# A change to a kernel

A Trainium2 kernel in raw Bass. Each change is traced through the code before it is run; then its result is given, and at the end why.

## The inputs

From the reference program:

~~~python
D_MODEL = 1024
BATCH = 1
SEQ = 1024
DEPTH = 2
CHUNK = 64
Q_BLOCK = 128
F32 = jnp.float32
HEAD_DIM = 64
N_HEADS_SB = 8
N_HEADS_FOX = 8
FORGET_BIAS = 3.0
N_HEADS_DSA = 16
DSA_LATENT = 192
DSA_ROPE = 64
DSA_KEY_DIM = DSA_ROPE + DSA_LATENT
DSA_V_HEAD = 64
IDX_HEADS = 16
IDX_DIM = 64
IDX_TOPK = 256
IDX_SCALE = (IDX_HEADS * IDX_DIM) ** -0.5
ROPE_THETA = 500000.0
D_FF = 2816
CONV_WIDTH = 3
LN_EPS = 1e-5
ALPHA = (2 * DEPTH) ** 0.25
BETA = (8 * DEPTH) ** -0.25
W_IN_AB = 3 * (N_HEADS_SB + N_HEADS_FOX) * HEAD_DIM + N_HEADS_FOX
W_IN_C = N_HEADS_DSA * DSA_KEY_DIM + DSA_ROPE + DSA_LATENT + IDX_HEADS * IDX_DIM + IDX_DIM + IDX_HEADS
kernel_name = 'hybrid_stickbreak_fox_dsa_convffn'
_drawn_inputs = setup_inputs
def setup_inputs(seed: int = 0) -> dict:
    key = jax.random.key(seed)
    ks = jax.random.split(key, 32)
    nrm = lambda k, shape, scale: jax.random.normal(k, shape, F32) * scale
    offsets = jax.random.randint(ks[1], (BATCH, 1), 0, 4096, dtype=jnp.int32)
    positions = (offsets + jnp.arange(SEQ, dtype=jnp.int32)[None, :]).astype(jnp.int32)
    inp = {'x': nrm(ks[0], (BATCH, SEQ, D_MODEL), 1.0), 'positions': positions}
    d_in = D_MODEL ** -0.5
    inp['l0_w_in'] = nrm(ks[2], (D_MODEL, W_IN_AB), d_in)
    inp['l0_b_f'] = FORGET_BIAS + nrm(ks[3], (N_HEADS_FOX,), 0.1)
    inp['l0_w_o'] = nrm(ks[4], (D_MODEL, D_MODEL), d_in * BETA)
    inp['l0_ln1_g'] = 1.0 + nrm(ks[5], (D_MODEL,), 0.02)
    inp['l0_ln1_b'] = nrm(ks[6], (D_MODEL,), 0.02)
    inp['l0_w_up'] = nrm(ks[7], (D_MODEL, 2 * D_FF), d_in)
    inp['l0_conv_w'] = nrm(ks[8], (CONV_WIDTH, D_FF), CONV_WIDTH ** -0.5)
    inp['l0_conv_b'] = nrm(ks[9], (D_FF,), 0.02)
    inp['l0_w_down'] = nrm(ks[10], (D_FF, D_MODEL), D_FF ** -0.5 * BETA)
    inp['l0_ln2_g'] = 1.0 + nrm(ks[11], (D_MODEL,), 0.02)
    inp['l0_ln2_b'] = nrm(ks[12], (D_MODEL,), 0.02)
    inp['l1_w_in'] = nrm(ks[13], (D_MODEL, W_IN_C), d_in)
    inp['l1_w_uv'] = nrm(ks[14], (N_HEADS_DSA, DSA_LATENT, DSA_V_HEAD), DSA_LATENT ** -0.5)
    inp['l1_w_o'] = nrm(ks[15], (N_HEADS_DSA * DSA_V_HEAD, D_MODEL), (N_HEADS_DSA * DSA_V_HEAD) ** -0.5 * BETA)
    inp['l1_ln1_g'] = 1.0 + nrm(ks[16], (D_MODEL,), 0.02)
    inp['l1_ln1_b'] = nrm(ks[17], (D_MODEL,), 0.02)
    inp['l1_w_up'] = nrm(ks[18], (D_MODEL, 2 * D_FF), d_in)
    inp['l1_conv_w'] = nrm(ks[19], (CONV_WIDTH, D_FF), CONV_WIDTH ** -0.5)
    inp['l1_conv_b'] = nrm(ks[20], (D_FF,), 0.02)
    inp['l1_w_down'] = nrm(ks[21], (D_FF, D_MODEL), D_FF ** -0.5 * BETA)
    inp['l1_ln2_g'] = 1.0 + nrm(ks[22], (D_MODEL,), 0.02)
    inp['l1_ln2_b'] = nrm(ks[23], (D_MODEL,), 0.02)
    return inp
def setup_inputs(seed=0):
    import zlib
    import numpy as np
    out = dict(_drawn_inputs(seed))
    spreads = {}
    factors = {'l0_b_f': 64.0,
     'l0_conv_b': 8.0,
     'l0_ln2_g': 2.688,
     'l1_ln1_g': 2.785,
     'l1_ln1_b': 2.782,
     'l1_conv_b': 8.0,
     'l1_ln2_g': 7.971,
     'l1_ln2_b': 8.211}
    for name, (base, spread) in spreads.items():
        noise = np.random.default_rng([zlib.crc32(name.encode()), seed]).standard_normal(out[name].shape)
        drawn = base * np.exp(spread * noise) if base else spread * noise
        out[name] = __import__('jax').numpy.asarray(drawn.astype(out[name].dtype))
    for name, factor in factors.items():
        out[name] = (out[name] * factor).astype(out[name].dtype)
    return out
~~~

## The kernel

This version passes the check below. Parts that the changes do not touch are left out, as marked.

~~~python
import numpy as np
from contextlib import ExitStack
import concourse.bass as bass
from concourse import mybir
F32 = mybir.dt.float32
BF16 = mybir.dt.bfloat16
I32 = mybir.dt.int32
ALU = mybir.AluOpType
ACT = mybir.ActivationFunctionType
AX = mybir.AxisListType
P = 128
D_MODEL = 1024
SEQ = 1024
DEPTH = 2
KT = D_MODEL // P
TB = SEQ // P
HALF = SEQ // 2
CHUNK = 64
HEAD_DIM = 64
N_SB = 8
N_FOX = 8
N_PAIRS = (N_SB + N_FOX) // 2
N_DSA = 16
LATENT = 192
ROPE = 64
# ... lines 26 to 30 left out
SB_SCALE = float(HEAD_DIM) ** -0.5
# ... lines 32 to 43 left out
BLOCKS = LATE_BLOCKS + EARLY_BLOCKS
GROUP = TB // 2
STEPS = 16
# ... lines 47 to 57 left out
def trailing(pair, slot, kind, prev, lag, after_turn=None):
# ... lines 59 to 65 left out
def wait_if(eng, semaphore, value):
    if not isinstance(value, int) or value > 0:
        eng.wait_ge(semaphore, value)
def wait_apart(eng, always, *waits):
    values = [(s, v if isinstance(v, int) else eng.to_reg(v)) for s, v in waits]
    eng.wait_ge(*always)
    for s, v in values:
        wait_if(eng, s, v)
# ... lines 74 to 76 left out
        self.base, self.used_base = dict(uses), dict(used)
        self.order, self.per_iter = [], {s: 0 for s in range(SLOTS)}
        for slot, _ in pieces:
# ... lines 80 to 88 left out
        slot = self.slot(n)
        return self.base[slot] + i * self.per_iter[slot] + self.order[n]
    def used(self, n, i):
        slot = self.slot(n)
        return self.used_base[slot] + i * self.per_iter[slot] + self.order[n]
def program(nc, t_in, out):
    with ExitStack() as ctx:
        start = (nc.sbuf_base + 63) // 64 * 64
        KB = 1024
        limit = nc.sbuf_usable_end - start
        def sb(name, shape, dt, at):
# ... lines 100 to 102 left out
        class Room:
            def __init__(self, at):
                self.at = at
            def __call__(self, name, shape, dt):
                t = sb(name, shape, dt, self.at)
                self.at += (int(np.prod(shape[1:])) * (2 if dt == BF16 else 4) + 31) // 32 * 32
                return t
        layer_sems = []
        def sem(name):
            layer_sems.append(nc.alloc_semaphore(name))
            return layer_sems[-1]
# ... lines 114 to 138 left out
        res_at = wroom.at
        x_res = wroom("x_res", [P, TB, D_MODEL], F32)
        arena = wroom.at
        ps = ctx.enter_context(nc.psum_tensor("ps", [P, 8, 512], F32))
# ... lines 143 to 151 left out
        feed_qkv = Feed(uses, used, lambda n, i: t_in["l0_qkv"][3 * i + n], [(0, 1024), (1, 1024), (2, 1024)],
                        N_PAIRS, counted=False)
# ... lines 154 to 171 left out
        def load_piece(sp, feed, n, i):
            slot, cols = feed.pieces[n]
            sp.wait_ge(w_split[slot], feed.use(n, i))
            sp.dma_start(w_stage[slot][:, 0:cols], feed.dram(n, i)).then_inc(w_loaded[slot], 16)
# ... lines 176 to 187 left out
        def split_piece(pool, feed, n, i):
            slot, cols = feed.pieces[n]
# ... lines 190 to 194 left out
            pool.tensor_tensor(w_lo[slot][:, 0:cols], w_stage[slot][:, 0:cols], w_hi[slot][:, 0:cols],
                               ALU.subtract).then_inc(w_split[slot], 1)
# ... lines 197 to 220 left out
        def row_product(pe, feed, n, bank, act_hi, act_lo, b, k, tiles):
            slot = feed.slot(n)
            rows = slice(b * P, (b + 1) * P)
# ... lines 224 to 238 left out
        def product_part(pe, feed, n, h, ks):
            slot, bank = feed.slot(n), 2 * n
# ... lines 241 to 248 left out
        def run_phases(*phases):
            with nc.Block() as block:
                @block.sync
                def _(sp):
# ... lines 253 to 255 left out
                def _(pool):
# ... lines 257 to 259 left out
                def _(pe):
# ... lines 261 to 263 left out
                def _(act):
# ... lines 265 to 267 left out
                def _(dve):
                    for p in phases:
                        p["vector"](dve)
        room = Room(arena)
        xt_f = room("xt_f", [P, KT, SEQ], F32)
        rope_rows = room("rope_rows", [P, 4], F32)
        wf_f = room("wf_f", [P, KT, 8], F32)
        wf_hi = room("wf_hi", [P, KT, 8], BF16)
        wf_lo = room("wf_lo", [P, KT, 8], BF16)
# ... lines 277 to 289 stand in the diff
        s_const = sem("const_step")
# ... lines 291 to 297 stand in the diff
        pi_b = float(np.floor(rest * 2 ** 17) / 2 ** 17)
        pi_c = float(np.float32(rest - pi_b))
        magic = 1.5 * 2 ** 23
# ... lines 301 to 307 left out
        def start_scalar(act):
# ... lines 309 to 312 left out
            for k in range(KT):
                act.wait_ge(s_xt[k], 16)
                act.activation(xt_hi[:, k, :], xt_f[:, k, :], ACT.Copy).then_inc(s_xh, 1)
# ... lines 316 to 325 left out
        def start_gpsimd(pool):
            steps = 0
            def done(ins):
                nonlocal steps
                steps += 1
                ins.then_inc(s_const, 1)
            done(pool.memset(ident[:, :], 0.0))
# ... lines 333 to 342 stand in the diff
            done(pool.affine_select(out=mask_strict[:, :], in_=mask_strict[:, :], compare_op=ALU.is_gt,
# ... lines 344 to 354 stand in the diff
            pool.tensor_tensor(wf_lo[:, :, :], wf_f[:, :, :], wf_hi[:, :, :], ALU.subtract).then_inc(s_wfl, 1)
            split_piece(pool, feed_qkv, 0, 0)
            split_piece(pool, feed_qkv, 1, 0)
            split_piece(pool, feed_qkv, 2, 0)
        def start_tensor(pe):
            pe.wait_ge(s_wfl, 1)
            for k in range(KT):
                pe.wait_ge(s_xl, k + 1)
                for h in range(2):
                    for m, (w, a) in enumerate(((wf_hi, xt_hi), (wf_hi, xt_lo), (wf_lo, xt_hi))):
                        mm = pe.matmul(ps[0:8, h, :], w[:, k, :], a[:, k, h * HALF:(h + 1) * HALF],
# ... lines 366 to 371 stand in the diff
            rotary_angles(dve, 0)
            gstep = 0
            def gthen(ins):
                nonlocal gstep
                gstep += 1
                ins.then_inc(s_gdve, 1)
                dve.wait_ge(s_gdve, gstep)
            dve.wait_ge(s_gact, 1)
# ... lines 380 to 393 stand in the diff
        prob = [low(f"prob{b}", [P, SEQ], F32) for b in range(2)]
        assert low.at <= arena
        room = Room(arena)
        mix_hi = room("mix_hi", [P, KT, SEQ], BF16)
        mix_lo = room("mix_lo", [P, KT, SEQ], BF16)
# ... lines 399 to 408 stand in the diff
            ("pos_f", "angle", "turns", "rope_c", "rope_s")]
        pt_hi = [room("pt_hi0", [P, TB, 512], BF16), room("pt_hi1", [P, TB // 2, 512], BF16)]
        pt_lo = [room("pt_lo0", [P, TB, 512], BF16), room("pt_lo1", [P, TB // 2, 512], BF16)]
        s_qk = sem("scores_ready")
        s_sfree = sem("score_bank_read")
        s_r, s_ab, s_e, s_ln, s_sc, s_sub = [sem(n) for n in
            ("relu_ready", "abs_ready", "exp_ready", "log1p_ready", "suffix_ready", "exponent_ready")]
        s_mx, s_nm, s_ri = sem("max_ready"), sem("neg_max_ready"), sem("inverse_ready")
        s_ph = sem("prob_hi_written")
# ... lines 418 to 424 stand in the diff
        def proj_half(pe, e, pair, units):
            n, bank = e // 2, proj_bank(e, pair)
            first = isinstance(pair, int) and pair == 0
            for u in units:
# ... lines 429 to 433 left out
                if e < 4:
                    h = e % 2
                    wh, wl = w_hi[n][:, u * P:(u + 1) * P], w_lo[n][:, u * P:(u + 1) * P]
                    for m, (w, a) in enumerate(((wh, xt_hi), (wh, xt_lo), (wl, xt_hi))):
                        mm = pe.matmul(ps[:, bank, :], w, a[:, u, h * HALF:(h + 1) * HALF],
# ... lines 439 to 448 left out
        def proj_slot(pe, slot, pair):
            for e, slots in enumerate(half_slots):
                if slot in slots:
                    at, of = slots.index(slot), len(slots)
                    proj_half(pe, e, pair, range((8 * at + of - 1) // of, (8 * at + 8 + of - 1) // of))
        def proj_ends(slot, pair, project, first):
            if slot == 0 and not first:
                return [(5, pair)]
            return [(e, pair + 1) for e, slots in enumerate(half_slots) if project and slots[-1] + 1 == slot]
        def proj_dst(e, pair):
            if e < 4:
                hi, lo = ((nq_hi, nq_lo), (nk_hi, nk_lo))[e // 2]
                cols = slice(e % 2 * HALF, (e % 2 + 1) * HALF)
                return hi[:, cols], lo[:, cols], ps[:, proj_bank(e, pair), :]
            hv = e - 4
            return (nv_hi[:, 4 * hv:4 * hv + 4, :], nv_lo[:, 4 * hv:4 * hv + 4, :],
                    ps[:, proj_bank(e, pair), :].rearrange("p (b n) -> p b n", b=4))
        def proj_evac_hi(act, e, pair):
# ... lines 467 to 473 stand in the diff
        def proj_evac_lo(dve, e, pair):
            hi, lo, src = proj_dst(e, pair)
            dve.wait_ge(s_pjh, 6 * pair + e + 1)
            dve.tensor_tensor(lo, src, hi, ALU.subtract).then_inc(s_pjl, 1)
        def make_current_qk(dve, hh, pair):
            wait_if(dve, s_qk, STEPS * (pair - 1) + 8 * (hh + 1))
            dve.wait_ge(s_pjl, 6 * pair + 4)
# ... lines 481 to 494 stand in the diff
                return [(at, 0, i + 1)]
            return [(at, 0, 4), (at + 1, 4, i - 3)]
        def group_end(t):
            return t % 8 // 4 if t % 4 == 3 else None
        class Turning:
            def __init__(self, tag, prob, parts, pt_hi, pt_lo, group_done):
                self.prob, self.parts = prob, parts
                self.pt_hi, self.pt_lo, self.group_done = pt_hi, pt_lo, group_done
                self.made = sem(f"{tag}_turned")
                self.hi = sem(f"{tag}_turned_hi")
                self.lo = sem(f"{tag}_turned_lo")
                assert BATCHES % 2 == 0
            def turn(self, pe, pair, t, weights, ready, in_parts):
                pe.wait_ge(weights, ready)
                for n, j0, m in batch_list(t):
                    wait_if(pe, self.lo, BATCHES * pair + n - 1)
                    for j in range(m):
                        dst, cols = ps[:, 5 + n % 2, j * P:(j + 1) * P], slice((j0 + j) * P, (j0 + j + 1) * P)
# ... lines 513 to 518 left out
            def views(self, t, n, j0, m):
                g, qs = t % 8 // 4, query_block(t) % 4 * P
                src = ps[:, 5 + n % 2, 0:m * P].rearrange("p (b n) -> p b n", b=m)
                return self.pt_hi[g][:, j0:j0 + m, qs:qs + P], self.pt_lo[g][:, j0:j0 + m, qs:qs + P], src
            def write_hi(self, act, pair, t):
                for n, j0, m in batch_list(t):
                    hi, _, src = self.views(t, n, j0, m)
# ... lines 526 to 528 left out
                    act.activation(hi, src, ACT.Copy).then_inc(self.hi, 1)
            def write_lo(self, dve, pair, t):
                for n, j0, m in batch_list(t):
                    hi, lo, src = self.views(t, n, j0, m)
                    dve.wait_ge(self.hi, BATCHES * pair + n + 1)
                    dve.tensor_tensor(lo, src, hi, ALU.subtract).then_inc(self.lo, 1)
# ... lines 535 to 537 left out
        parts0 = [[sb(f"prob_{n}{b}", [P, SEQ], BF16, z_at[b] + 2 * KB * a) for a, n in enumerate(("hi", "lo"))]
                  for b in range(4)]
        turning = Turning("att0", prob, parts0, pt_hi, pt_lo, s_pv)
        def slots_of(kind, prev, last):
            return range(STEPS if kind else TURN_LAG[prev] + last)
        def group_in(slot, after_turn, pair, kind, prev):
            k, p, t = trailing(pair, slot, kind, prev, None, after_turn)
            if not k or group_end(t) is None:
                return None
            return p, 2 * (t // 8) + group_end(t)
        def pair_tensor(pe, pair, kind, prev, project):
            for slot in slots_of(kind, prev, 5):
# ... lines 550 to 560 stand in the diff
                        bank = ps[:, 2 * (t % 2) + c // 512, :]
# ... lines 562 to 573 stand in the diff
                    mm.then_inc(s_qk, 1)
                    if project:
                        proj_slot(pe, slot, pair + 1)
                for part, cuts in enumerate((((0, 3), (0, 1)), ((3, TB), (1, TB // 2)))):
                    found = group_in(slot, 2 + part, pair, kind, prev)
                    if not found:
                        continue
                    p, group = found
                    hh, g = group // 2, group % 2
                    if g == 0 and part == 0:
# ... lines 584 to 597 stand in the diff
                    opening_product(pe, slot, 1, feed_o0, mix_hi, mix_lo, (s_ol, 4 * (N_PAIRS - 1)),
                                    (s_sfree, STEPS * N_PAIRS))
                kind_then, p, t = trailing(pair, slot, kind, prev, None, 0)
                if prev is None and kind_then and t == 0:
                    pe.wait_ge(s_pjl, 6)
                if kind_then == "sb":
                    turning.turn(pe, p, t, s_wsb, STEPS * p + t + 1, False)
                elif kind_then == "fox":
# ... lines 606 to 613 stand in the diff
                t, n = slot, (query_block(slot) + 1) * P
                for e, p in proj_ends(slot, pair, project, prev is None) if kind else ():
                    proj_evac_hi(act, e, p)
                turned, p, at = trailing(pair, slot, kind, prev, None, 1)
                if turned:
                    if prev is None and at == 0:
                        act.wait_ge(s_tabst, 64)
                    turning.write_hi(act, p, at)
# ... lines 622 to 630 stand in the diff
                    act.activation(score_z[t % 4][:, 0:n], banks(2 * (t % 2))[:, 0:n], ACT.Copy,
                                   scale=SB_SCALE).then_inc(s_sfree, 1)
                two_back, p2, t2 = trailing(pair, slot, kind, prev, 2)
                n2 = (query_block(t2) + 1) * P
                if two_back == "fox":
                    act.wait_ge(s_ri, STEPS * (p2 - N_SB // 2) + t2 + 1)
                    wait_if(act, turning.made, turning.prob_free(p2, t2))
                    act.activation(parts0[t2 % 4][0][:, 0:n2], prob[t2 % 4][:, 0:n2], ACT.Copy,
                                   scale=row_inv[:, t2 % 4:t2 % 4 + 1]).then_inc(s_ph, 1)
                if kind == "fox":
                    act.wait_ge(s_nm, STEPS * (pair - N_SB // 2) + t + 1)
                    if t < 4 and prev == "sb":
# ... lines 643 to 646 left out
                    act.activation(prob[t % 4][:, 0:n], banks(2 * (t % 2))[:, 0:n], ACT.Exp, scale=SB_SCALE,
# ... lines 648 to 654 left out
                if one_back == "sb":
                    act.wait_ge(s_e, STEPS * p1 + t1 + 1)
                    act.activation(soft, soft, ACT.Ln, bias=1.0).then_inc(s_ln, 1)
                if two_back == "sb":
# ... lines 659 to 661 left out
        def pair_vector(dve, pair, kind, prev, project):
            own = pair - N_SB // 2
            for slot in slots_of(kind, prev, 5):
                t, n = slot, (query_block(slot) + 1) * P
                for e, p in proj_ends(slot, pair, project, prev is None) if kind else ():
                    proj_evac_lo(dve, e, p)
                turned, p, at = trailing(pair, slot, kind, prev, None, 1)
                if turned:
                    turning.write_lo(dve, p, at)
# ... lines 671 to 679 stand in the diff
                    z = score_z[t % 4][:, 0:n]
                    dve.wait_ge(s_sfree, STEPS * pair + t + 1)
                    wait_if(dve, s_sc, STEPS * pair + t - 1)
# ... lines 683 to 686 left out
                if kind == "fox":
                    dve.wait_ge(s_qk, STEPS * pair + t + 1)
# ... lines 689 to 691 left out
                    dve.tensor_scalar(neg_max[:, t % 4:t % 4 + 1], row_max[:, t % 4:t % 4 + 1], -SB_SCALE, None,
                                      ALU.mult).then_inc(s_nm, 1)
                if kind1 == "fox":
# ... lines 695 to 698 left out
                if two_back == "fox":
                    dve.wait_ge(s_ph, STEPS * (p2 - N_SB // 2) + t2 + 1)
                    dve.scalar_tensor_tensor(parts0[t2 % 4][1][:, 0:n2], prob[t2 % 4][:, 0:n2],
                                             row_inv[:, t2 % 4:t2 % 4 + 1], parts0[t2 % 4][0][:, 0:n2],
                                             ALU.mult, ALU.subtract).then_inc(s_wfox, 1)
                if kind1 == "sb":
# ... lines 705 to 707 left out
                    dve.tensor_tensor_scan(prob[t1 % 4][:, back], prob[t1 % 4][:, back], soft_a[t1 % 2][:, back],
                                           0.0, ALU.add, ALU.add).then_inc(s_sc, 1)
# ... lines 710 to 723 left out
        def split_qkv_lo(pool, n, pair):
            pool.wait_ge(w_cast[n], feed_qkv.use(n, pair) + 1)
            pool.tensor_tensor(w_lo[n][:, :], w_stage[n][:, :], w_hi[n][:, :], ALU.subtract).then_inc(w_split[n], 1)
        def pair_gpsimd_sb(pool, pair):
            for t in range(STEPS):
                n = (query_block(t) + 1) * P
                pool.wait_ge(s_sc, STEPS * pair + t + 1)
                pool.tensor_tensor(prob[t % 4][:, 0:n], score_z[t % 4][:, 0:n], prob[t % 4][:, 0:n],
                                   ALU.subtract).then_inc(s_sub, 1)
                if t == 2:
                    split_qkv_hi(pool, 2, pair + 1)
                elif t == 3:
                    split_qkv_lo(pool, 2, pair + 1)
                elif t in (6, 11):
# ... lines 738 to 753 stand in the diff
            each(eng, N_PAIRS - 1, "fox", "fox", False)
            each(eng, N_PAIRS, None, "fox", False)
        def rotary_angles(dve, t):
# ... lines 757 to 765 left out
            then(dve.tensor_scalar(turns[:, :], angle[:, :], inv_2pi, magic, ALU.mult, ALU.add), 3)
            then(dve.tensor_scalar(turns[:, :], turns[:, :], -magic, None, ALU.add), 4)
            for n, c in enumerate((pi_a, pi_b, pi_c)):
                then(dve.scalar_tensor_tensor(angle[:, :], turns[:, :], -c, angle[:, :], ALU.mult, ALU.add), 5 + n)
# ... lines 770 to 776 left out
        def rotary_finish(dve, t):
# ... lines 778 to 780 left out
            dve.tensor_scalar(rope_c[:, :], rope_c[:, :], -2.0, 1.0, ALU.mult, ALU.add).then_inc(s_tab, 1)
            dve.tensor_scalar(rope_s[:, :], rope_s[:, :], rope_rows[:, 2 * t + 1:2 * t + 2], None,
                              ALU.mult).then_inc(s_tab, 1)
        def rotary_store(act, t):
            act.wait_ge(s_tab, 11 * t + 11)
            for c, tab in enumerate((rope_c, rope_s)):
# ... lines 787 to 789 left out
            load_first(sp, feed_o0)
            sp.wait_ge(s_tabst, 64)
        def heads_gpsimd(pool):
# ... lines 793 to 800 stand in the diff
                split_qkv_hi(pool, 2, pair + 1)
                split_qkv_lo(pool, 2, pair + 1)
# ... lines 803 to 813 stand in the diff
        def heads_tensor(pe):
            for e in range(6):
                proj_half(pe, e, 0, range(8))
# ... lines 817 to 822 stand in the diff
            rotary_store(act, 0)
            proj_evac_hi(act, 0, 0)
            proj_evac_hi(act, 1, 0)
            rotary_sines(act, 1)
            act.preload_act_table_set("natural_log_exp_and_others")
# ... lines 828 to 833 stand in the diff
            proj_evac_lo(dve, 0, 0)
            proj_evac_lo(dve, 1, 0)
            rotary_angles(dve, 1)
# ... lines 837 to 848 left out
        def back_and_norm(tag, feed, tiles, act_hi, act_lo, names, free_at, bank_of, next_feed, early, load_x=None,
                          final=None, after=None, started=None):
            room = Room(free_at)
# ... lines 852 to 857 left out
            s_st, s_mv, s_ve, s_sd, s_rs = [sem(f"{tag}_{n}") for n in
# ... lines 859 to 863 left out
            def block_done(eng, g, j):
                n = g * tiles + tiles - 1
                if j < GROUP - 1:
                    eng.wait_ge(s_blk, (GROUP - 1) * g + j + 1)
                else:
                    eng.wait_ge(w_used[feed.slot(n)], feed.used(n, 0) + 1)
            def turn_banks(i):
                if i < GROUP:
                    bank = bank_of[1 if i == 2 else 0]
                    return bank, bank + 1
                return (bank_of[0], bank_of[1]) if i % 2 == 0 else (bank_of[2], bank_of[3])
            def turned_views(i):
                lo_bank, hi_bank = turn_banks(i)
                cols = slice(BLOCKS[i] * P, (BLOCKS[i] + 1) * P)
# ... lines 878 to 880 left out
            def sync_program(sp):
# ... lines 882 to 899 left out
                if final is not None:
# ... lines 901 to 903 left out
                    sp.wait_ge(s_out, 16 * TB)
# ... lines 905 to 908 left out
            def tensor_program(pe):
# ... lines 910 to 976 left out
                pe.wait_ge(s_nl, 2 * TB)
                for n in range(4):
                    unit(n, 0, range(KT))
            def scalar_program(act):
# ... lines 981 to 984 left out
                def highs(i):
                    act.wait_ge(s_nt, i + 1)
                    for hi, _, src in turned_views(i):
                        act.activation(hi, src, ACT.Copy).then_inc(s_nh, 1)
# ... lines 989 to 1004 left out
            def vector_program(dve):
                def accumulate(i):
# ... lines 1007 to 1010 left out
                    dve.scalar_tensor_tensor(x_res[:, b, :], x_res[:, b, :], ALPHA, banks(bank_of[j]), ALU.mult,
                                             ALU.add).then_inc(s_acc, 1)
# ... lines 1013 to 1019 left out
                    dve.tensor_scalar(ln_rstd[:, b:b + 1], ln_mv[:, b, 1:2], LN_EPS, None, ALU.add).then_inc(s_ve, 1)
                def normalize(i):
# ... lines 1022 to 1024 left out
                    dve.scalar_tensor_tensor(x_res[:, b, :], x_res[:, b, :], ln_mv[:, b, 0:1], g_rows[:, :],
                                             ALU.subtract, ALU.mult).then_inc(s_g, 1)
# ... lines 1027 to 1030 left out
                    dve.scalar_tensor_tensor(x_res[:, b, :], x_res[:, b, :], ln_rstd[:, b:b + 1], b_rows[:, :],
                                             ALU.mult, ALU.add).then_inc(s_b, 1)
                def lows(i):
                    for h, (hi, lo, src) in enumerate(turned_views(i)):
                        dve.wait_ge(s_nh, 2 * i + h + 1)
                        dve.tensor_tensor(lo, src, hi, ALU.subtract).then_inc(s_nl, 1)
# ... lines 1037 to 1074 left out
        def feed_forward_up(tag, feed, conv_rows, next_feed):
# ... lines 1076 to 1081 left out
            s_gt, s_cv, s_ge, s_hm, s_hh, s_hl = [sem(f"{tag}_{n}") for n in
# ... lines 1083 to 1099 left out
            def scalar_program(act):
                with act.Fori(0, feed.iters) as i:
                    for a in range(2):
                        act.wait_ge(w_used[2 * a], feed.used(2 * a, i) + 1)
                        act.wait_ge(s_cv, 3 * (2 * i))
                        act.activation(gate[a][:, 2:SEQ + 2], banks(4 * a), ACT.Copy).then_inc(s_gt, 1)
# ... lines 1106 to 1108 left out
                        act.activation(hid_hi[:, 2 * i + a, :], conv[a][:, :], ACT.Copy).then_inc(s_hh, 1)
            def vector_program(dve):
                dve.wait_ge(s_cw, 16)
                dve.wait_ge(s_zero, 2)
                with dve.Fori(0, feed.iters) as i:
                    for a in range(2):
# ... lines 1115 to 1119 left out
                        dve.tensor_scalar(conv[a][:, :], gate[a][:, 0:SEQ], tap(0), tap(3), ALU.mult,
                                          ALU.add).then_inc(s_cv, 1)
                        dve.wait_ge(s_cv, 3 * m + 1)
                        dve.scalar_tensor_tensor(conv[a][:, :], gate[a][:, 1:SEQ + 1], tap(1), conv[a][:, :],
                                                 ALU.mult, ALU.add).then_inc(s_cv, 1)
                        dve.wait_ge(s_cv, 3 * m + 2)
                        dve.scalar_tensor_tensor(conv[a][:, :], gate[a][:, 2:SEQ + 2], tap(2), conv[a][:, :],
                                                 ALU.mult, ALU.add).then_inc(s_cv, 1)
# ... lines 1128 to 1131 left out
                        dve.tensor_tensor(hid_lo[:, m, :], conv[a][:, :], hid_hi[:, m, :],
                                          ALU.subtract).then_inc(s_hl, 1)
# ... lines 1134 to 1169 left out
        room = Room(arena)
# ... lines 1171 to 1197 left out
        def copy_strip(act, bank, kind, wait_prev):
# ... lines 1199 to 1207 left out
        def index_sync(sp):
            for t, tab in ((0, rope_i), (2, rope_q)):
                for c in range(2):
                    rows = P if t == 0 else ROPE
# ... lines 1212 to 1292 left out
        def index_vector(dve):
            for h in range(2):
                other = slice(64, 128) if h == 0 else slice(0, 64)
# ... lines 1296 to 1299 left out
            def rotate(m, kind, rotated, tabs):
                rows = {"idx": P, "lat": ROPE, "plain": 0}[kind]
# ... lines 1302 to 1353 left out
        room = Room(after_score)
# ... lines 1355 to 1468 left out
        room = Room(arena + 8 * KB + 2 * TB * LATENT * 2 + (sum(span) * 2 + 31) // 32 * 32)
# ... lines 1470 to 1500 left out
        def move_parts(eng, pair, t, far):
# ... lines 1502 to 1504 left out
            g, qs = t % 8 // 4, query_block(t) % 4 * P
# ... lines 1506 to 1508 left out
            dst = pt7[g][:, :, j0:j0 + m, qs:qs + P]
# ... lines 1510 to 1518 left out
        def up_views(group, pair):
            hh, g = group // 2, group % 2
            rows, cols = slice(hh * 64, hh * 64 + 64), slice((1 - g) * 512, (1 - g) * 512 + 512)
# ... lines 1522 to 1524 left out
        def latent_tensor(pe, pair, kind, prev):
            for slot in slots_of(kind, prev, 7):
                if kind:
# ... lines 1528 to 1532 left out
                    qs = slice(i * P, (i + 1) * P)
# ... lines 1534 to 1542 left out
                for part, cuts in enumerate((((0, 2), (0, 1)), ((2, 4), (1, 2)), ((4, TB), (2, TB // 2)))):
                    found = group_in(slot, 2 + part, pair, kind, prev)
                    if not found:
                        continue
                    p, group = found
# ... lines 1548 to 1554 left out
                    for ct, parts in enumerate((((val_hi, low_cols, 0), (val_hi, low_cols, 1),
                                                 (val_lo, low_cols, 0)),
                                                ((val_hi, both, 0), (val_hi, high_cols, 1)))):
                        _, _, dst = context_views(ct)
                        if part == 0 and ct == 1:
                            wait_if(pe, s_upl, 4 * p + group)
                        for j in range(*cuts[g]):
                            qs = max(0, j - 4) * P if g == 0 else j * P
                            ends = j == (TB, TB // 2)[g] - 1
# ... lines 1564 to 1575 left out
                found = group_in(slot, 5, pair, kind, prev)
                if found:
                    p, group = found
# ... lines 1579 to 1581 left out
                    _, _, dst = up_views(group, p)
# ... lines 1583 to 1588 left out
        def latent_scalar(act, pair, kind, prev):
            for slot in slots_of(kind, prev, 7):
                turned, p, at = trailing(pair, slot, kind, prev, None, 1)
# ... lines 1592 to 1595 left out
                found = group_in(slot, 6, pair, kind, prev)
# ... lines 1597 to 1717 left out
def tiles(w, cols=P):
# ... lines 1719 to 1723 left out
    rows = np.zeros((P, 4), np.float32)
# ... lines 1725 to 1788 left out
~~~

## The check

Each version is built for the chip and then run in the instruction-level simulator with its race detector on. The run must end, and the outputs must be finite and agree with the reference within bounds. A version can fail by a data race, a semaphore race, a deadlock, NaN or inf, wrong values, a read of memory that it has not written, or a refusal by the build. The simulator fills memory that was never written with NaN and refuses most reads of bytes that still belong to an earlier tile.

## Change 1, to the kernel above

~~~diff
--- before.py
+++ after.py
@@ -277,13 +277,13 @@
         gate_b = room("gate_b", [8, 1], F32)
         low = Room(res_at)
         cum_rows = low("cum_rows", [96, SEQ], BF16)
-        cum_pick = low("cum_pick", [96, N_FOX, P], BF16)
         gate_x = room("gate_x", [8, SEQ], F32)
         gate_a = room("gate_a", [8, SEQ], F32)
         gate_m = room("gate_m", [8, SEQ], F32)
         gate_c = room("gate_c", [8, SEQ], F32)
         gate_p = room("gate_p", [8, SEQ], BF16)
         tables = nc.dram_tensor("rope_tables", (4, P, SEQ), F32, kind="Internal").ap()
+        cum_dram = nc.dram_tensor("cum_rows", (N_FOX, 3, SEQ), BF16, kind="Internal").ap()
         s_pos, s_wf = sem("pos_loaded"), sem("wf_loaded")
         s_xt = [sem(f"xt_loaded{k}") for k in range(KT)]
         s_xh, s_xl = sem("xt_hi_written"), sem("xt_lo_written")
@@ -291,7 +291,7 @@
         s_wfh, s_wfl = sem("wf_hi_written"), sem("wf_lo_written")
         s_tab, s_sin, s_tabst = sem("table_step"), sem("table_sin"), sem("table_stored")
         s_gmm, s_gact, s_gdve = sem("gate_product"), sem("gate_act"), sem("gate_dve")
-        CONST_STEPS, GATE_STEPS = 14, 10
+        CONST_STEPS, GATE_STEPS, QK_COPIES = 9, 10, 6
         inv_2pi = float(np.float32(1 / (2 * np.pi)))
         pi_a = 6.28125
         rest = 2 * np.pi - pi_a
@@ -333,10 +333,8 @@
             done(pool.memset(ident_b[:, :], 0.0))
             done(pool.memset(mask_strict[:, :], 0.0))
             done(pool.memset(mask_causal[:, :], 0.0))
-            done(pool.memset(cum_pick[:, :, :], 0.0))
-            done(pool.memset(cum_rows[:, :], 0.0))
             done(pool.memset(ones[:, :], 1.0))
-            pool.wait_ge(s_const, 7)
+            pool.wait_ge(s_const, 5)
             for m in (ident, ident_b):
                 done(pool.affine_select(out=m[:, :], in_=m[:, :], compare_op=ALU.not_equal, fill=1.0,
                                         base=0, pattern=[[-1, P]], channel_multiplier=1))
@@ -344,11 +342,6 @@
                                     fill=MASKED, base=0, pattern=[[-1, P]], channel_multiplier=1))
             done(pool.affine_select(out=mask_causal[:, :], in_=mask_causal[:, :], compare_op=ALU.is_ge,
                                     fill=MASKED, base=0, pattern=[[-1, P]], channel_multiplier=1))
-            for r in range(3):
-                done(pool.affine_select(out=cum_pick[:, :, :], in_=cum_pick[:, :, :],
-                                        compare_op=ALU.not_equal, fill=-1.0 / SB_SCALE, base=-32 * r,
-                                        pattern=[[-1, N_FOX], [0, P]], channel_multiplier=1))
-                pool.wait_ge(s_const, steps)
             pool.wait_ge(s_wf, 32)
             pool.tensor_copy(wf_hi[:, :, :], wf_f[:, :, :]).then_inc(s_wfh, 1)
             pool.wait_ge(s_wfh, 1)
@@ -366,6 +359,10 @@
                                        start=(k == 0 and m == 0), stop=(k == KT - 1 and m == 2))
             mm.then_inc(s_gmm, 1)
         def start_vector(dve):
+            for hh in range(2):
+                other = slice((1 - hh) * HEAD_DIM, (2 - hh) * HEAD_DIM)
+                dve.memset(q_ext[hh][other, :], -1.0 / SB_SCALE).then_inc(s_half, 1)
+                dve.memset(k_ext[hh][other, :], 0.0).then_inc(s_half, 1)
             for k in range(KT):
                 dve.wait_ge(s_xh, k + 1)
                 dve.tensor_tensor(xt_lo[:, k, :], xt_f[:, k, :], xt_hi[:, k, :], ALU.subtract).then_inc(s_xl, 1)
@@ -380,14 +377,13 @@
             gthen(dve.tensor_scalar(gate_m[:, :], gate_x[:, :], 0.0, None, ALU.min))
             dve.wait_ge(s_gact, 4)
             gthen(dve.tensor_tensor_scan(gate_c[:, :], gate_m[:, :], gate_a[:, :], 0.0, ALU.add, ALU.subtract))
-            dve.wait_ge(s_const, 6)
             for r in range(3):
                 gthen(dve.tensor_copy(gate_p[:, :], gate_c[:, :]))
                 gthen(dve.tensor_copy(cum_rows[32 * r:32 * r + 8, :], gate_p[:, :]))
                 if r < 2:
                     gthen(dve.tensor_tensor(gate_c[:, :], gate_c[:, :], gate_p[:, :], ALU.subtract))
-        low = Room(res_at + 4 * KB)
-        pick_now = low("pick_now", [96, 2, P], BF16)
+        low = Room(res_at + 2 * KB)
+        mix_t, mix_f = low("mix_t", [P, 512], F32), low("mix_f", [P, 512], F32)
         z_at = [low.at, low.at + 4 * KB]
         score_z = [low(f"score_z{b}", [P, SEQ], F32) for b in range(2)]
         soft_a = [low(f"soft_a{b}", [P, SEQ], F32) for b in range(2)]
@@ -399,10 +395,11 @@
         prob += [room(f"prob{b}", [P, SEQ], F32) for b in range(2, 4)]
         z_at += [room.at, room.at + 4 * KB]
         score_z += [room(f"score_z{b}", [P, SEQ], F32) for b in range(2, 4)]
-        q_both, k_twice = [[room(f"{n}{hh}", [P, SEQ], BF16) for hh in range(2)] for n in ("q_both", "k_twice")]
-        k_lo = room("k_lo", [P, SEQ], BF16)
+        q_both, k_twice, q_ext, k_ext = [[room(f"{n}{hh}", [P, SEQ], BF16) for hh in range(2)]
+                                         for n in ("q_both", "k_twice", "q_ext", "k_ext")]
         nq_hi, nq_lo, nk_hi, nk_lo = [room(n, [P, SEQ], BF16) for n in ("nq_hi", "nq_lo", "nk_hi", "nk_lo")]
-        v_hi, v_lo, nv_hi, nv_lo = [room(n, [P, TB, P], BF16) for n in ("v_hi", "v_lo", "nv_hi", "nv_lo")]
+        v_both = [room(f"v_both{hh}", [P, TB, P], BF16) for hh in range(2)]
+        nv_hi, nv_lo = [room(n, [P, TB, P], BF16) for n in ("nv_hi", "nv_lo")]
         scratch = Room(room.at)
         pos_i = scratch("pos_i", [P, SEQ], I32)
         pos_f, angle, turns, rope_c, rope_s = [scratch(n, [P, SEQ], F32) for n in
@@ -418,7 +415,10 @@
         s_wsb, s_wfox = sem("sb_weights_ready"), sem("fox_weights_ready")
         s_pv, s_oh, s_ol = sem("pv_ready"), sem("mix_hi_written"), sem("mix_lo_written")
         s_pj, s_pjh, s_pjl = sem("projected"), sem("proj_hi_written"), sem("proj_lo_written")
-        s_cur, s_curv, s_pick = sem("qk_current"), sem("v_current"), sem("pick_current")
+        s_cur, s_curv = sem("qk_current"), sem("v_current")
+        s_cum, s_cumk = sem("cum_stored"), [sem(f"cum_current{hh}") for hh in range(2)]
+        s_ot, s_os = sem("mix_part_copied"), sem("mix_summed")
+        s_half = sem("halves_set")
         half_slots = [(0, 1), (2, 3, 4), (5, 6, 7), (8, 9), (10, 11, 12), (13, 14, 15)]
         def proj_bank(e, pair):
             return 2 + e if isinstance(pair, int) and pair == 0 else 4
@@ -467,7 +467,7 @@
             hi, _, src = proj_dst(e, pair)
             act.wait_ge(s_pj, 6 * pair + e + 1)
             if e == 0:
-                wait_if(act, s_cur, 10 * pair)
+                wait_if(act, s_cur, 2 * QK_COPIES * pair)
             if e == 4:
                 wait_if(act, s_curv, 4 * pair)
             act.activation(hi, src, ACT.Copy).then_inc(s_pjh, 1)
@@ -481,14 +481,21 @@
             rows = slice(hh * HEAD_DIM, (hh + 1) * HEAD_DIM)
             other = slice((1 - hh) * HEAD_DIM, (2 - hh) * HEAD_DIM)
             for dst, to, src in ((q_both[hh], rows, nq_hi), (q_both[hh], other, nq_lo), (k_twice[hh], rows, nk_hi),
-                                 (k_twice[hh], other, nk_hi), (k_lo, rows, nk_lo)):
+                                 (k_twice[hh], other, nk_hi), (q_ext[hh], rows, nq_hi), (k_ext[hh], rows, nk_lo)):
                 dve.tensor_copy(dst[to, :], src[rows, :]).then_inc(s_cur, 1)
         def make_current_v(dve, hh, pair):
             wait_if(dve, s_pv, 4 * (pair - 1) + 2 * (hh + 1))
             dve.wait_ge(s_pjl, 6 * pair + 6)
             cols = slice(hh * HEAD_DIM, (hh + 1) * HEAD_DIM)
-            for dst, src in ((v_hi, nv_hi), (v_lo, nv_lo)):
-                dve.tensor_copy(dst[:, :, cols], src[:, :, cols]).then_inc(s_curv, 1)
+            other = slice((1 - hh) * HEAD_DIM, (2 - hh) * HEAD_DIM)
+            for to, src in ((cols, nv_hi), (other, nv_lo)):
+                dve.tensor_copy(v_both[hh][:, :, to], src[:, :, cols]).then_inc(s_curv, 1)
+        def load_cum(act, hh, pair):
+            act.wait_ge(s_qk, STEPS * (pair - 1) + 8 * (hh + 1))
+            at = (1 - hh) * HEAD_DIM
+            act.dma_start(k_ext[hh][at:at + 3, :],
+                          cum_dram[bass.ds(2 * (pair - N_SB // 2) + hh, 1)].rearrange("a r s -> (a r) s")
+                          ).then_inc(s_cumk[hh], 16)
         def batch_list(t):
             i, at = query_block(t), batches_through(t) - (2 if query_block(t) >= 4 else 1)
             if i < 4:
@@ -550,11 +557,10 @@
                 if kind:
                     t, i, hh = slot, query_block(slot), slot // 8
                     n = (i + 1) * P
-                    rows = slice(hh * HEAD_DIM, (hh + 1) * HEAD_DIM)
                     if t % 8 == 0:
-                        pe.wait_ge(s_cur, 10 * pair + 5 * (hh + 1))
+                        pe.wait_ge(s_cur, QK_COPIES * (2 * pair + hh + 1))
                         if kind == "fox":
-                            pe.wait_ge(s_pick, 2 * (pair - N_SB // 2) + hh + 1)
+                            pe.wait_ge(s_cumk[hh], 16 * (pair - N_SB // 2 + 1))
                     wait_if(pe, s_sfree, STEPS * pair + t - 1)
                     for c in range(0, n, 512):
                         w = min(512, n - c)
@@ -562,12 +568,9 @@
                         ends = c + w == n
                         qs = slice(i * P, (i + 1) * P)
                         parts = [(q_both[hh][:, qs], k_twice[hh][:, c:c + w]),
-                                 (q_both[hh][rows, qs], k_lo[rows, c:c + w])]
+                                 (q_ext[hh][:, qs], k_ext[hh][:, c:c + w])]
                         for m, (a, b) in enumerate(parts):
-                            mm = pe.matmul(bank[:, 0:w], a, b, start=(m == 0), stop=(m == 1 and kind == "sb" and not ends))
-                        if kind == "fox":
-                            mm = pe.matmul(bank[:, 0:w], pick_now[:, hh, :], cum_rows[:, c:c + w],
-                                           start=False, stop=not ends)
+                            mm = pe.matmul(bank[:, 0:w], a, b, start=(m == 0), stop=(m == 1 and not ends))
                         if ends:
                             mask = mask_strict if kind == "sb" else mask_causal
                             mm = pe.matmul(bank[:, w - P:w], ident_b[:, :], mask[:, :], start=False, stop=True)
@@ -584,14 +587,13 @@
                         pe.wait_ge(s_curv, 4 * p + 2 * (hh + 1))
                     if part == 0:
                         pe.wait_ge(turning.lo, BATCHES * p + batches_through(4 * group + 3))
-                        wait_if(pe, s_ol, 4 * p + group)
+                        wait_if(pe, s_os, 4 * p + group)
                     for j in range(*cuts[g]):
                         qs = max(0, j - 4) * P if g == 0 else j * P
                         ends = j == (TB, TB // 2)[g] - 1
-                        for m, (v, pt) in enumerate(((v_hi, pt_hi), (v_lo, pt_hi), (v_hi, pt_lo))):
-                            mm = pe.matmul(ps[hh * 64:hh * 64 + 64, 7, qs:512], v[:, j, hh * 64:hh * 64 + 64],
-                                           pt[g][:, j, qs:512], start=(j == 0 and m == 0),
-                                           stop=(ends and m == 2), skip_group_check=True)
+                        for m, pt in enumerate((pt_hi, pt_lo)):
+                            mm = pe.matmul(ps[:, 7, qs:512], v_both[hh][:, j, :], pt[g][:, j, qs:512],
+                                           start=(j == 0 and m == 0), stop=(ends and m == 1), skip_group_check=True)
                     if part == 1:
                         mm.then_inc(s_pv, 1)
                 if not kind:
@@ -606,8 +608,9 @@
                     turning.turn(pe, p, t, s_wfox, STEPS * (p - N_SB // 2) + t + 1, True)
         def mix_views(group, pair):
             hh, g = group // 2, group % 2
-            rows, cols = slice(hh * 64, hh * 64 + 64), slice((1 - g) * 512, (1 - g) * 512 + 512)
-            return mix_hi[rows, pair, cols], mix_lo[rows, pair, cols], ps[rows, 7, :]
+            rows, other = slice(hh * 64, hh * 64 + 64), slice((1 - hh) * 64, (2 - hh) * 64)
+            cols = slice((1 - g) * 512, (1 - g) * 512 + 512)
+            return mix_hi[rows, pair, cols], mix_lo[rows, pair, cols], rows, other
         def pair_scalar(act, pair, kind, prev, project):
             own = pair - N_SB // 2
             for slot in slots_of(kind, prev, 5):
@@ -622,9 +625,21 @@
                 found = group_in(slot, 4, pair, kind, prev)
                 if found:
                     p, group = found
-                    hi, _, src = mix_views(group, p)
+                    _, _, rows, other = mix_views(group, p)
                     act.wait_ge(s_pv, 4 * p + group + 1)
-                    act.activation(hi, src, ACT.Copy).then_inc(s_oh, 1)
+                    act.activation(mix_t[rows, :], ps[other, 7, :], ACT.Copy).then_inc(s_ot, 1)
+                found = group_in(slot, 5, pair, kind, prev)
+                if found:
+                    p, group = found
+                    hi, _, rows, _ = mix_views(group, p)
+                    act.wait_ge(s_os, 4 * p + group + 1)
+                    act.activation(hi, mix_f[rows, :], ACT.Copy).then_inc(s_oh, 1)
+                if kind == "fox" and slot == 0:
+                    load_cum(act, 1, pair)
+                if project and slot == 11 and (kind == "fox" or isinstance(pair, int) and pair == N_SB // 2 - 1):
+                    if kind == "sb":
+                        act.wait_ge(s_cum, 48)
+                    load_cum(act, 0, pair + 1)
                 if kind == "sb":
                     act.wait_ge(s_qk, STEPS * pair + t + 1)
                     wait_if(act, s_sub, STEPS * pair + t - 3)
@@ -671,9 +686,16 @@
                 found = group_in(slot, 4, pair, kind, prev)
                 if found:
                     p, group = found
-                    hi, lo, src = mix_views(group, p)
+                    _, _, rows, _ = mix_views(group, p)
+                    dve.wait_ge(s_ot, 4 * p + group + 1)
+                    wait_if(dve, s_ol, 4 * p + group)
+                    dve.tensor_tensor(mix_f[rows, :], ps[rows, 7, :], mix_t[rows, :], ALU.add).then_inc(s_os, 1)
+                found = group_in(slot, 5, pair, kind, prev)
+                if found:
+                    p, group = found
+                    hi, lo, rows, _ = mix_views(group, p)
                     dve.wait_ge(s_oh, 4 * p + group + 1)
-                    dve.tensor_tensor(lo, src, hi, ALU.subtract).then_inc(s_ol, 1)
+                    dve.tensor_tensor(lo, mix_f[rows, :], hi, ALU.subtract).then_inc(s_ol, 1)
                 kind1, p1, t1 = trailing(pair, slot, kind, prev, 1)
                 n1 = (query_block(t1) + 1) * P
                 if kind == "sb":
@@ -738,16 +760,12 @@
                     split_qkv_hi(pool, t // 11, pair + 2)
                 elif t in (7, 12):
                     split_qkv_lo(pool, t // 12, pair + 2)
-        def pick_head(pool, pair, hh):
-            if not isinstance(pair, int) or pair > N_SB // 2:
-                pool.wait_ge(s_qk, STEPS * (pair - 1) + 8 * (hh + 1))
-            pool.tensor_copy(pick_now[:, hh:hh + 1, :],
-                             cum_pick[:, bass.ds(2 * (pair - N_SB // 2) + hh, 1), :]).then_inc(s_pick, 1)
         def all_pairs(eng, each):
             first_fox = N_SB // 2
             each(eng, 0, "sb", None, True)
-            with eng.Fori(1, first_fox) as pair:
+            with eng.Fori(1, first_fox - 1) as pair:
                 each(eng, pair, "sb", "sb", True)
+            each(eng, first_fox - 1, "sb", "sb", True)
             each(eng, first_fox, "fox", "sb", True)
             with eng.Fori(first_fox + 1, N_PAIRS - 1) as pair:
                 each(eng, pair, "fox", "fox", True)
@@ -793,8 +811,6 @@
             for n in range(2):
                 split_qkv_hi(pool, n, 1)
                 split_qkv_lo(pool, n, 1)
-            for hh in range(2):
-                pick_head(pool, N_SB // 2, hh)
             with pool.Fori(0, N_SB // 2) as pair:
                 pair_gpsimd_sb(pool, pair)
             with pool.Fori(N_SB // 2, N_PAIRS - 2) as pair:
@@ -803,11 +819,8 @@
                 for n in range(2):
                     split_qkv_hi(pool, n, pair + 2)
                     split_qkv_lo(pool, n, pair + 2)
-                    pick_head(pool, pair + 1, n)
             split_qkv_hi(pool, 2, N_PAIRS - 1)
             split_qkv_lo(pool, 2, N_PAIRS - 1)
-            for hh in range(2):
-                pick_head(pool, N_PAIRS - 1, hh)
             split_first(pool, feed_o0, (3,))
             pool.wait_ge(s_pj, 6 * N_PAIRS)
             split_first(pool, feed_o0, (0, 1, 2))
@@ -817,6 +830,7 @@
             pe.wait_ge(s_gact, 1)
             pe.wait_ge(s_gdve, GATE_STEPS)
             pe.wait_ge(s_const, CONST_STEPS)
+            pe.wait_ge(s_half, 4)
             all_pairs(pe, pair_tensor)
         def heads_scalar(act):
             rotary_sines(act, 0)
@@ -828,6 +842,9 @@
             for e in range(2, 6):
                 proj_evac_hi(act, e, 0)
             rotary_store(act, 1)
+            act.wait_ge(s_gdve, GATE_STEPS)
+            for r in range(3):
+                act.dma_start(cum_dram[:, r, :], cum_rows[32 * r:32 * r + 8, :]).then_inc(s_cum, 16)
             all_pairs(act, pair_scalar)
         def heads_vector(dve):
             rotary_finish(dve, 0)
~~~

### Trace

1. The diff, hunk by hunk.
 - `cum_pick` goes; DRAM tensor `cum_dram` [8, 3, 1024] comes; `CONST_STEPS` 14→9, `QK_COPIES` = 6.
 - GpSimd loses two memsets, three selects and their waits; its inner wait is 5.
 - `start_vector` gains four memsets on `q_ext`/`k_ext` with `s_half`, and loses `dve.wait_ge(s_const, 6)`.
 - The low room starts at `res_at + 2 KB` with `mix_t`, `mix_f`; `pick_now` goes.
 - `q_ext`, `k_ext`, `v_both` replace `k_lo`, `v_hi`, `v_lo`. Semaphores `s_cum`, `s_cumk`, `s_ot`, `s_os`, `s_half` are new.
 - `s_cur` counts, the copies and `load_cum` change.
 - Score products become two per chunk; PV uses 128 output rows of bank 7.
 - Mix evacuation becomes two stages (offsets 4 and 5).
 - `pick_head` goes; pair 3 is peeled; ScalarE stores `cum_rows` to DRAM.

2. Constant counts. The memsets are ident, ident_b, mask_strict, mask_causal, ones: 5, matching the new wait. Four selects give 9 = `CONST_STEPS`. Gate steps: the loop gives 3+3+2 = 8, plus the mask minimum and the scan, makes 10, so `GATE_STEPS` holds. The removed wait guarded the zeroing of `cum_rows`. Is an unwritten row read now? Only `cum_rows[32 * r:32 * r + 8, :]` is stored, exactly the rows that VectorE copies.

3. Low room in bytes. `cum_rows` 0–2048, `mix_t` to 4096, `mix_f` to 6144, then `score_z` 8192, `soft_a` 8192, `prob` 8192 end at 30720. `x_res` holds 32768, so `assert low.at <= arena` holds.

4. Arena room. `mix_hi` and `mix_lo` take 32 KB, prob2/3 reach 40 KB, score_z2/3 reach 48 KB, `q_both` and `k_twice` reach 56 KB, `q_ext` 60 KB, `k_ext` 64 KB. Do the early memsets strike start-phase tiles? Those end at 32768 + 32 + 256 + 128 + 128 + 32 + 16384 + 2048 = 51776 bytes, below 57344. `scratch` starts after `nv_lo`, at 80 KB. No overlap. The room grows 6 KB to 104 KB; the address of `arena` rests on left-out lines, so the total cannot be formed.

5. Is every row of the extended operands defined? For hh=0, `q_ext[0]` rows 64–127 hold -8.0, exact in BF16; rows 0–63 come from `nq_hi`. `k_ext[0]` rows 64–127 hold 0, rows 0–63 come from `nk_lo`. For sb the extra term is -8·0. For fox, rows 64–66 hold the three parts of the cumulative gate, so the term is -8·(sum), the former `cum_pick` value. `pe.wait_ge(s_half, 4)` stands before `all_pairs`, and `make_current_qk` reaches only `rows`.

6. `s_cur` values. Six copies per head: pair 0 gives 6 and 12; PE waits `QK_COPIES * (2 * pair + hh + 1)` = 6, 12; pair 3 gives 42, 48. `proj_evac_hi` waits 12·pair before overwriting `nq_hi`, that is, all copies of earlier pairs. The tiles of head hh are overwritten only after `s_qk` reaches 16(pair-1)+8(hh+1). Consistent.

7. `cum_dram` path. ScalarE waits `s_gdve` 10, then issues three stores, each adding 16 to `s_cum`. Before the first load it waits 48, the full total, so no partial count passes. The Trainium skill's DMA page says only the completion semaphore orders dependent DMAs; this wait supplies it, and later loads follow it on the same sequencer.

8. `load_cum` schedule. Head 0 of pair 4 is loaded at slot 11 of pair 3, waiting `s_qk` 16·3+8 = 56: all head 0 reads of pair 3. Head 1 of pair 4 is loaded at slot 0 of pair 4, waiting 64. Pairs 5, 6 and 7 get head 0 from `project` pairs 4, 5, 6, and head 1 at their own slot 0. PE waits `s_cumk[hh]` 16, 32, 48, 64. Can two loads share one count? The next load waits on `s_qk` products which themselves waited on the previous full count, so no. The memset of `k_ext` is also behind: those products follow `s_half`. The transfer touches three partitions, disjoint from the `rows` copies.

9. Can the slot 0 load wait for ever? It needs PE past the slot 15 product of the pair before. That product needs `s_sfree` at +14, given by ScalarE by slot 13. Nothing in that product needs ScalarE's next slot 0. The peeled pair 3 is needed for the `isinstance` test and runs on TensorE, ScalarE and VectorE through `all_pairs`; `Fori(1, 3)` covers 1 and 2.

10. PV. `v_both[hh]` has V-high in its own columns, V-low in the others; bank 7 receives 128 rows. `start` occurs once, at j=0, m=0, with qs=0, so all 512 columns are begun. The sum of halves adds V-low·P-low, a closer value. `s_curv` still gains two per head, and the overwrite waits for `s_pv` 4(pair-1)+2(hh+1).

11. Bank 7 sharing. ScalarE reads after `s_pv` 4p+group+1; VectorE reads after `s_ot` at the same count; PE restarts the bank after `wait_if(pe, s_os, 4 * p + group)`. The three never overlap. The add has one PSUM input and one SBUF input on equal start partitions, and the ScalarE copy moves a 64-row half, writing FP32 to SBUF.

12. Reuse of the temporaries. `mix_t` for the next group follows `s_pv`, which follows `s_os`, its last reader. `mix_f` is rewritten after `s_ol` 4p+group; that increment waited `s_oh`, so both readers are done. At group 0 of pair 0 the zero wait is skipped with nothing pending.

13. Does the offset 5 stage run for the last group? The body of `trailing` is left out. If lag means t = slot - lag, as offsets 1 and 2 are used, t=15 falls at `TURN_LAG + 4`, the last index of `range(TURN_LAG + 5)`. It fits, without a spare slot.

14. Tail. `mix_t` and `mix_f` sit in the bytes of `x_res` until the last `s_ol`. The wait ahead of the residual load is left out, so nothing is charged. The DRAM tensor shares the name "cum_rows" with an SBUF tile; the Trainium skill does not say whether that is refused.

15. No printed line shows a fault. The riskiest new access is the DMA into `k_ext` while PE uses it; `act.wait_ge(s_qk, STEPS * (pair - 1) + 8 * (hh + 1))` and the `s_cumk` wait close it. What remains is the unseen residual load, the space total and the name. The forecast is a pass.

Verdict before the run: it passes the check (chance of passing: 73 in 100).

### Result

The version passed the check. It also gave the right result on a Trainium2 chip.

## Why change 1 passed

A near version failed with a data race:

~~~text
RaceCondition: Single-core race (core 0)
WRITE(mix_f_90) without proper synchronization with prior op READ(mix_f_90) which is DVE instruction #922, but this WRITE is only synchronized with DVE instructions through #921.
Prior Instruction I-10909 : DVE TensorTensor wait:S[mix_hi_written]>=31 out=[dt.bfloat16@mix_lo_98_set+531968:[[8192, 64], [1, 512]]] in=[dt.float32@mix_f_90_set+32768:[[512, 64], [1, 512]], dt.bfloat16@mix_hi_97_set+531968:[[8192, 64], [1, 512]]] op=AluOpType.subtract  update:S[mix_lo_written]++1
[cut]
~~~

From that version to this one:

~~~diff
--- before.py
+++ after.py
@@ -689,4 +689,5 @@
                     _, _, rows, _ = mix_views(group, p)
                     dve.wait_ge(s_ot, 4 * p + group + 1)
+                    wait_if(dve, s_ol, 4 * p + group)
                     dve.tensor_tensor(mix_f[rows, :], ps[rows, 7, :], mix_t[rows, :], ALU.add).then_inc(s_os, 1)
                 found = group_in(slot, 5, pair, kind, prev)
~~~

The weakest place is `mix_f`, a single buffer that VectorE fills with its add and reads again in `dve.tensor_tensor(lo, mix_f[rows, :], hi, ALU.subtract)`. TensorE now reopens bank 7 after `wait_if(pe, s_os, 4 * p + group)`. That covers the bank but not the subtraction, which signals `s_ol`. `wait_if(dve, s_ol, 4 * p + group)` ahead of the add covers it.

The near version lacks only that line. Its message names the earlier read as DVE #922, waiting for `mix_hi_written` to reach 31: pair 7, group 2, on rows 64–127. The write is likely the add of pair 7, group 3, on the same rows. It was ordered only through #921, likely the `write_lo` of turn 15, which stands just before that subtraction in the same slot and which TensorE awaits through `turning.lo`. With the line, the add waits for `s_ol` 31, the subtraction's own increment.

The deciding rule comes from the message: program order on VectorE does not count as synchronization between this read and the later write. The Trainium skill's VectorE page warns of same-engine read-after-write without a semaphore; it measures no such write-after-read. The near version on a chip: not run.

The trace in hindsight. The forecast was right, and step 12 decided it: it names `s_ol` at 4p+group as the wait before `mix_f` is rewritten and sees that the subtraction's own wait on `s_oh` covers the ScalarE reader too. Steps 4, 13 and 14 rested on left-out lines: the address of `arena`, the body of `trailing`, and the wait before the residual load. The pass settles for the checker that the space suffices, that the last group's offset 5 stage runs, that the residual load does not race, and that the doubled name "cum_rows" is accepted. The correct chip result agrees for that run.

To carry over. When a change adds a single staging buffer and releases the PSUM bank at an earlier semaphore, check that the next write of the buffer is ordered after its last reader by a wait, direct or through another engine, or an explicit drain, even when both run on VectorE.
